# A change to a kernel

A Trainium2 kernel in Tile. Each change is traced through the code before it is run; then its result is given, and at the end why.

## The inputs

From the reference program:

~~~python
D_MODEL = 1024
BATCH = 1
SEQ = 512
DEPTH = 1
GRID_W = 64
CTX_LEN = 256
EPS = 1e-6
ROPE_THETA = 10000.0
V_HEAD_DIM = 128
QK_NOPE_DIM = 128
QK_ROPE_DIM = 64
Q_LORA_RANK = 256
KV_LORA_RANK = 256
MLA_HEADS = D_MODEL // (2 * V_HEAD_DIM)
MLA_WIDTH = MLA_HEADS * V_HEAD_DIM
QK_HEAD_DIM = QK_NOPE_DIM + QK_ROPE_DIM
Q_BLOCK = 128
HGRN_KEY_DIM = 128
HGRN_VAL_DIM = 128
HGRN_HEADS = D_MODEL // (2 * HGRN_VAL_DIM)
HGRN_WIDTH = HGRN_HEADS * HGRN_KEY_DIM
CHUNK = 64
MIX_WIDTH = MLA_WIDTH + HGRN_HEADS * HGRN_VAL_DIM
IN_SIZES = (Q_LORA_RANK, KV_LORA_RANK, QK_ROPE_DIM,
            HGRN_WIDTH, HGRN_WIDTH, HGRN_WIDTH, HGRN_WIDTH, HGRN_WIDTH)
IN_COLS = sum(IN_SIZES)
D_FF = -(-8 * D_MODEL // (3 * 256)) * 256
kernel_name = "hymba_mla_hgrn2_dit_block"
_drawn_inputs = setup_inputs
def setup_inputs(seed: int = 0) -> dict:
    key = jax.random.key(seed)
    ks = jax.random.split(key, 24)
    def nrm(k, shape, scale):
        return jax.random.normal(k, shape, jnp.float32) * scale
    def gain(k, shape):
        return 1.0 + nrm(k, shape, 0.05)
    return {
        "x": nrm(ks[0], (BATCH, SEQ, D_MODEL), 1.0),
        "c": nrm(ks[1], (BATCH, D_MODEL), 1.0),
        "ctx": nrm(ks[2], (BATCH, CTX_LEN, D_MODEL), 1.0),
        "c_ctx": nrm(ks[3], (D_MODEL,), 1.0),
        "w_mod": nrm(ks[4], (DEPTH, D_MODEL, 6 * D_MODEL), 0.5 * D_MODEL ** -0.5),
        "b_mod": nrm(ks[5], (DEPTH, 6 * D_MODEL), 0.02),
        "g_norm_mix": gain(ks[6], (DEPTH, D_MODEL)),
        "g_norm_ffn": gain(ks[7], (DEPTH, D_MODEL)),
        "w_in": nrm(ks[8], (DEPTH, D_MODEL, IN_COLS), D_MODEL ** -0.5),
        "g_q_norm": gain(ks[9], (DEPTH, Q_LORA_RANK)),
        "w_uq": nrm(ks[10], (DEPTH, Q_LORA_RANK, MLA_HEADS * QK_HEAD_DIM), Q_LORA_RANK ** -0.5),
        "g_kv_norm": gain(ks[11], (DEPTH, KV_LORA_RANK)),
        "w_ukv": nrm(ks[12], (DEPTH, KV_LORA_RANK, MLA_HEADS * (QK_NOPE_DIM + V_HEAD_DIM)), KV_LORA_RANK ** -0.5),
        "lb_fwd": nrm(ks[13], (DEPTH + 1, HGRN_WIDTH), 0.1),
        "lb_bwd": nrm(ks[14], (DEPTH + 1, HGRN_WIDTH), 0.1),
        "g_hgrn_norm": gain(ks[15], (DEPTH, HGRN_VAL_DIM)),
        "w_out": nrm(ks[16], (DEPTH, MIX_WIDTH, D_MODEL), MIX_WIDTH ** -0.5),
        "w_gate": nrm(ks[17], (DEPTH, D_MODEL, D_FF), D_MODEL ** -0.5),
        "w_up": nrm(ks[18], (DEPTH, D_MODEL, D_FF), D_MODEL ** -0.5),
        "w_down": nrm(ks[19], (DEPTH, D_FF, D_MODEL), D_FF ** -0.5),
        "g_final": gain(ks[20], (D_MODEL,)),
    }
def setup_inputs(seed=0):
    import zlib
    import numpy as np
    out = dict(_drawn_inputs(seed))
    spreads = {}
    factors = {'ctx': 5.502,
     'c_ctx': 2.919,
     'g_norm_mix': 3.839,
     'g_norm_ffn': 3.576,
     'g_q_norm': 8.0,
     'w_uq': 3.214,
     'g_kv_norm': 8.0,
     'lb_fwd': 7.306,
     'lb_bwd': 7.534,
     'g_hgrn_norm': 7.772}
    for name, (base, spread) in spreads.items():
        noise = np.random.default_rng([zlib.crc32(name.encode()), seed]).standard_normal(out[name].shape)
        drawn = base * np.exp(spread * noise) if base else spread * noise
        out[name] = __import__('jax').numpy.asarray(drawn.astype(out[name].dtype))
    for name, factor in factors.items():
        out[name] = (out[name] * factor).astype(out[name].dtype)
    return out
~~~

## The kernel

This version passes the check below.

~~~python
import math
from contextlib import ExitStack
import numpy as np
import concourse.bass as bass
import concourse.tile as tile
from concourse import mybir
from concourse._compat import with_exitstack
F32 = mybir.dt.float32
F32R = mybir.dt.float32r
I32 = mybir.dt.int32
AF = mybir.ActivationFunctionType
ALU = mybir.AluOpType
AX = mybir.AxisListType
P = 128
DM = 1024
KT = DM // P
NL = 512
NC = 256
NT = NL + NC
NH = 4
CH = 64
NCH = NL // CH
DFF = 2816
FT = DFF // P
EPS = 1e-6
SCALE = 1.0 / math.sqrt(192.0)
UNIT = 1024
NW_IN = 25
VC = {}
_off = 0
for _n, _w in (("c", 8), ("cc", 8), ("bmod", 48), ("gmix", 8), ("gffn", 8), ("gq", 2),
               ("gkv", 2), ("lb", 16), ("gon", 1), ("gfin", 8)):
    VC[_n] = (_off, _off + _w)
    _off += _w
NVEC = _off
CC = {}
_off = 0
for _n, _w in (("ident", 128), ("sel", 2), ("cos", 512), ("sin", 512)):
    CC[_n] = (_off, _off + _w)
    _off += _w
NCST = _off
@with_exitstack
def block_kernel(ctx: ExitStack, tc: tile.TileContext, xT, ctxT, vec, cin, cst, msk, rst, wm, wmt, wi, wqkv, wo, wgu, wd, out):
    nc = tc.nc
    def pool(name, side, bufs=1):
        return tc.alloc_tile_pool(name=name, bufs=bufs, side=side, reuse_waits="tile")
    psum = ctx.enter_context(tc.tile_pool(name="psum", bufs=4, space=bass.MemoryType.PSUM))
    uid = [0]
    def nm(s):
        uid[0] += 1
        return f"{s}_{uid[0]}"
    def big():
        return psum.tile([P, 2, 512], F32, tag="big", name=nm("big"), bufs=2)
    def sm():
        return psum.tile([P, 512], F32, tag="sm", name=nm("sm"), bufs=4)
    L0 = pool("L0", "left")
    cs = L0.tile([P, NCST], F32, name="cs")
    vc = L0.tile([P, NVEC], F32, name="vc")
    ones = L0.tile([P, P], F32, name="ones")
    epst = L0.tile([P, 1], F32, name="epst")
    nc.sync.dma_start(vc, vec)
    nc.vector.memset(ones, 1.0)
    nc.vector.memset(epst, EPS)
    epst2 = L0.tile([P, 1], F32, name="epst2")
    def V(name):
        a, b = VC[name]
        return vc[:, a:b]
    def C(name):
        a, b = CC[name]
        return cs[:, a:b]
    ident = C("ident")
    units = []
    for u in range(NW_IN):
        units.append(("wi", wi[u], UNIT))
    for u in range(4):
        units.append(("wqkv", wqkv[u], UNIT))
    for u in range(8):
        units.append(("wo", wo[u], UNIT))
    for u in range(2 * FT):
        units.append(("wgu", wgu[u], UNIT))
    for n in range(KT):
        for part in range(3):
            w = UNIT if part < 2 else DFF - 2 * UNIT
            units.append(("wd", wd[n][:, part * UNIT : part * UNIT + w], w))
    made = []
    stage = {"pool": L0, "f": 3, "s": 3}
    def make_unit(i):
        kind, src, w = units[i]
        f = L0.tile([P, UNIT], F32, tag="wf", name=nm("wf"), bufs=3)
        nc.sync.dma_start(f[:, :w], src)
        if kind == "wo" and i >= WO0 + 4:
            hi = stage["pool"].tile([P, UNIT], F32R, tag="rh", name=nm("rh"), bufs=4)
            lo = stage["pool"].tile([P, UNIT], F32R, tag="rl", name=nm("rl"), bufs=4)
        elif i == GU0 + 3:
            hi = N2.tile([P, UNIT], F32R, tag="xh", name=nm("xh"), bufs=1)
            lo = N2.tile([P, UNIT], F32R, tag="xl", name=nm("xl"), bufs=1)
        else:
            hi = L0.tile([P, UNIT], F32R, tag="wh", name=nm("wh"), bufs=3)
            lo = L0.tile([P, UNIT], F32R, tag="wl", name=nm("wl"), bufs=3)
        nc.scalar.copy(hi[:, :w], f[:, :w])
        nc.vector.tensor_sub(lo[:, :w], f[:, :w], hi[:, :w].bitcast(F32))
        made.append((hi, lo))
    WO0 = NW_IN + 4
    GU0 = WO0 + 8
    WD0 = GU0 + 2 * FT
    def prefetch(n):
        while len(made) < min(n, len(units)):
            make_unit(len(made))
    def unit(i, ahead=2):
        prefetch(i + 1 + ahead)
        return made[i]
    def mm3(o, L, R, start, stop):
        (lh, ll), (rh, rl) = L, R
        nc.tensor.matmul(o, lh, rh, start=start, stop=False, skip_group_check=True)
        nc.tensor.matmul(o, lh, rl, start=False, stop=False, skip_group_check=True)
        nc.tensor.matmul(o, ll, rh, start=False, stop=stop, skip_group_check=True)
    def sl(t, f):
        return f(t[0]), f(t[1])
    side = []
    def tick(n=1):
        for _ in range(n):
            for g in list(side[:3]):
                if next(g, 1):
                    side.remove(g)
    def drain():
        while side:
            tick()
    def rstd_sums(sqs, ntok):
        nb = ntok // P
        pss = sm()
        for b in range(nb):
            for j, s in enumerate(sqs):
                nc.tensor.matmul(pss[:, 2 * b : 2 * b + 2], s[:, b * P : (b + 1) * P], ones[:, 0:2],
                                 start=(j == 0), stop=(j == len(sqs) - 1), skip_group_check=True)
        return pss[:, 0 : 2 * nb : 2], nb
    def newton(r, t, v, n):
        for _ in range(n):
            nc.vector.tensor_mul(t, r, r)
            nc.vector.scalar_tensor_tensor(t, t, -0.5, v, op0=ALU.mult, op1=ALU.mult)
            nc.vector.scalar_tensor_tensor(r, t, 1.5, r, op0=ALU.add, op1=ALU.mult)
    def rstd_cols(tp, sums, dim, fast=False):
        src, n = sums
        v = tp.tile([P, 4], F32, tag="rs_v", name=nm("rsv"), bufs=2)[:, :n]
        t = tp.tile([P, 4], F32, tag="rs_t", name=nm("rst"), bufs=2)[:, :n]
        r = tp.tile([P, 4], F32, tag="rs_r", name=nm("rsr"), bufs=2)[:, :n]
        if fast:
            nc.scalar.activation(r, src, AF.Sqrt, bias=epst, scale=1.0 / dim)
            nc.vector.tensor_scalar(v, src, 1.0 / dim, EPS, op0=ALU.mult, op1=ALU.add)
            nc.vector.reciprocal(r, r)
            newton(r, t, v, 1)
        else:
            i = tp.tile([P, 4], I32, tag="rs_i", name=nm("rsi"), bufs=2)[:, :n]
            nc.vector.tensor_scalar(v, src, 1.0 / dim, EPS, op0=ALU.mult, op1=ALU.add)
            nc.vector.tensor_scalar(i, v.bitcast(I32), 1, None, op0=ALU.arith_shift_right)
            nc.vector.tensor_scalar(r.bitcast(I32), i, -1.0, float(0x5F3759DF), op0=ALU.mult, op1=ALU.add)
            newton(r, t, v, 3)
        return r, n
    def rstd_diag(tp, cols):
        r, nb = cols
        dg = tp.tile([P, 4, P], F32, tag="rs_d", name=nm("rsd"), bufs=1)
        for b in range(nb):
            if b % 2:
                nc.scalar.activation(dg[:, b, :], ident, AF.Copy, scale=r[:, b : b + 1])
            else:
                nc.vector.tensor_scalar(dg[:, b, :], ident, r[:, b : b + 1], None, op0=ALU.mult)
        return dg, nb
    def rstd_spread(diag):
        dg, nb = diag
        pb = sm()
        for b in range(nb):
            nc.tensor.matmul(pb[:, b * P : (b + 1) * P], ones, dg[:, b, :], start=True, stop=True,
                             skip_group_check=True)
        return pb
    def rstd_bcast(tp, sqs, ntok, dim, fast=False):
        return rstd_spread(rstd_diag(tp, rstd_cols(tp, rstd_sums(sqs, ntok), dim, fast)))
    D = pool("D", "right")
    onh = D.tile([P, NH, NL], F32R, name="onh")
    onl = D.tile([P, NH, NL], F32R, name="onl")
    shg = D.tile([P, NH, NL], F32, name="shg")
    scb = D.tile([P, DM], F32, name="scb")
    E = pool("E", "right")
    cqh = E.tile([P, 2, NL], F32R, name="cqh")
    cql = E.tile([P, 2, NL], F32R, name="cql")
    ckh = E.tile([P, 2, NT], F32R, name="ckh")
    ckl = E.tile([P, 2, NT], F32R, name="ckl")
    B = pool("B", "right")
    hh = B.tile([P, KT, NL], F32R, name="hh")
    hl = B.tile([P, KT, NL], F32R, name="hl")
    gh = B.tile([P, KT, NC], F32R, name="gh")
    gl = B.tile([P, KT, NC], F32R, name="gl")
    A = pool("A", "right")
    xs = A.tile([P, KT, NL], F32, name="xs")
    xc = A.tile([P, KT, NC], F32, name="xc")
    csil = L0.tile([P, KT, 32], F32, name="csil")
    nc.gpsimd.memset(csil, 0.0)
    ce = A.tile([P, 16], F32, name="ce")
    nc.sync.dma_start(cs[:, : CC["cos"][0]], cst[:, : CC["cos"][0]])
    for k in range(KT):
        nc.sync.dma_start(xs[:, k, :], xT[:, k, :])
    def load_wm(u):
        f = A.tile([P, UNIT], F32, tag="wm", name=nm("wm"), bufs=4)
        nc.sync.dma_start(f, wm[u])
        return f
    wms = [load_wm(0), load_wm(1)]
    for k in range(0, KT, 4):
        nc.sync.dma_start(xc[:, k : k + 4, :], ctxT[:, k : k + 4, :])
    prefetch(1)
    wms += [load_wm(2), load_wm(3)]
    nc.scalar.activation(ce, vc[:, 0:16], AF.Exp, scale=-1.0)
    nc.vector.tensor_scalar(ce, ce, 1.0, None, op0=ALU.add)
    nc.vector.reciprocal(ce, ce)
    nc.vector.tensor_mul(csil[:, :, 0:1], vc[:, 0:8].rearrange("p (k o) -> p k o", o=1),
                         ce[:, 0:8].rearrange("p (k o) -> p k o", o=1))
    nc.vector.tensor_mul(csil[:, :, 1:2], vc[:, 8:16].rearrange("p (k o) -> p k o", o=1),
                         ce[:, 8:16].rearrange("p (k o) -> p k o", o=1))
    lb = L0.tile([P, 8], F32, name="lb")
    oml = L0.tile([P, 8], F32, name="oml")
    noml = L0.tile([P, 8], F32, name="noml")
    lm = A.tile([P, 8], F32, name="lm")
    l0 = A.tile([P, 8], F32, name="l0")
    l1 = A.tile([P, 8], F32, name="l1")
    lbv = V("lb")
    nc.vector.tensor_max(lm, lbv[:, 0:8], lbv[:, 8:16])
    nc.vector.tensor_sub(l0, lbv[:, 0:8], lm)
    nc.vector.tensor_sub(l1, lbv[:, 8:16], lm)
    nc.scalar.activation(l0, l0, AF.Exp)
    nc.scalar.activation(l1, l1, AF.Exp)
    nc.vector.tensor_add(l1, l0, l1)
    nc.vector.reciprocal(l1, l1)
    nc.vector.tensor_mul(lb, l0, l1)
    nc.vector.tensor_scalar(oml, lb, -1.0, 1.0, op0=ALU.mult, op1=ALU.add)
    nc.vector.tensor_scalar(noml, lb, 1.0, None, op0=ALU.subtract)
    dummy = A.tile([P, 1], F32, name="dummy")
    nc.scalar.activation(dummy, epst, AF.Sqrt)
    acl = A.tile([P, NL], F32, name="acl")
    acc = A.tile([P, NC], F32, name="acc")
    for k in range(KT):
        sq_ = A.tile([P, NL], F32, tag="t512", name=nm("sql"), bufs=2) if k else acl
        nc.scalar.activation(sq_, xs[:, k, :], AF.Square)
        if k:
            nc.vector.tensor_add(acl, acl, sq_)
    rl, rc = acl, acc
    def modvec(k):
        ps = sm()
        for j in range(2):
            f = wms[2 * k + j]
            for kk in range(4):
                g = kk
                nc.tensor.matmul(ps[32 * g : 32 * g + 32, :256], csil[:, 4 * j + kk, :], f[:, kk * 256 : (kk + 1) * 256],
                                 start=(j == 0), stop=(j == 1), skip_group_check=True, tile_position=(0, 32 * g))
            if 2 * k + j + 4 < 2 * KT:
                wms.append(load_wm(2 * k + j + 4))
        sb = A.tile([P, 256], F32, tag="modsb", name=nm("modsb"), bufs=2)
        nc.vector.tensor_copy(sb, ps[:, :256])
        return sb
    def modsel(k, sb):
        p2 = sm()
        for j in range(2):
            nc.tensor.matmul(p2[:, 2 * j : 2 * j + 2], sb[:, j * P : (j + 1) * P], C("sel"), start=True, stop=True,
                             skip_group_check=True)
        ab = A.tile([P, 4], F32, tag="ab", name=nm("ab"), bufs=3)
        nc.vector.tensor_scalar(ab[:, 0:2], p2[:, 0:2], bm[:, 8 + k : 9 + k], 1.0, op0=ALU.add, op1=ALU.add)
        nc.vector.tensor_scalar(ab[:, 0:2], ab[:, 0:2], V("gmix")[:, k : k + 1], None, op0=ALU.mult)
        nc.vector.tensor_scalar(ab[:, 2:4], p2[:, 2:4], bm[:, k : k + 1], None, op0=ALU.add)
        return ab
    def make_h(src, r, n, k, ab, j, oh, ol):
        t = A.tile([P, n], F32, tag=f"t{n}", name=nm("tl"), bufs=2)
        nc.vector.scalar_tensor_tensor(t, src[:, k, :], ab[:, j : j + 1], r, op0=ALU.mult, op1=ALU.mult)
        nc.scalar.activation(oh[:, k, :], t, AF.Identity, bias=ab[:, 2 + j : 3 + j])
        nc.vector.scalar_tensor_tensor(ol[:, k, :], t, ab[:, 2 + j : 3 + j], oh[:, k, :].bitcast(F32), op0=ALU.add,
                                       op1=ALU.subtract)
    bm = V("bmod")
    Cv = pool("Cv", "left")
    vt = Cv.tile([P, 6, 512], F32, name="vt")
    sb = modvec(0)
    pb = rstd_bcast(A, [acl], NL, DM, fast=True)
    ab = modsel(0, sb)
    make_h(xs, pb, NL, 0, ab, 0, hh, hl)
    nc.scalar.copy(rl, pb)
    for k in range(KT):
        sq_ = A.tile([P, NC], F32, tag="t256", name=nm("sqc"), bufs=2) if k else acc
        nc.scalar.activation(sq_, xc[:, k, :], AF.Square)
        if k:
            nc.vector.tensor_add(acc, acc, sq_)
    pb = rstd_bcast(A, [acc], NC, DM, fast=True)
    nc.scalar.copy(rc, pb[:, :NC])
    make_h(xc, rc, NC, 0, ab, 1, gh, gl)
    g0 = [big(), big()]
    g0c = [sm(), sm()]
    vacc = [g0[0][:, 0, :], g0[0][:, 1, :], g0[1][:, 0, :], g0[1][:, 1, :], g0c[0], g0c[1]]
    nxt = modvec(1)
    for k in range(KT):
        w = unit(k // 2, 1)
        if k + 1 < KT:
            abn = modsel(k + 1, nxt)
            make_h(xs, rl, NL, k + 1, abn, 0, hh, hl)
            make_h(xc, rc, NC, k + 1, abn, 1, gh, gl)
        R = sl(w, lambda t: t[:, (k % 2) * 512 : (k % 2) * 512 + 512])
        for tt in range(6):
            if tt < 4:
                L = (hh[:, k, tt * P : (tt + 1) * P], hl[:, k, tt * P : (tt + 1) * P])
            else:
                L = (gh[:, k, (tt - 4) * P : (tt - 3) * P], gl[:, k, (tt - 4) * P : (tt - 3) * P])
            mm3(vacc[tt], L, R, k == 0, k == KT - 1)
            if tt == 2 and k + 2 < KT:
                nxt = modvec(k + 2)
    for tt in range(6):
        if tt % 2:
            nc.scalar.copy(vt[:, tt, :], vacc[tt])
        else:
            nc.vector.tensor_copy(vt[:, tt, :], vacc[tt])
    A.release()
    mod = L0.tile([P, 4, 8], F32, name="mod")
    nc.sync.dma_start(scb, cin.rearrange("(o c) -> o c", o=1).to_broadcast([P, DM]))
    scs = shg.rearrange("p h t -> p (h t)")[:, :DM]
    nc.scalar.activation(scs, scb, AF.Sigmoid)
    nc.vector.tensor_mul(scb, scb, scs)
    scx = cs[:, CC["cos"][0] : CC["cos"][0] + DM]
    def late_mod(i):
        sc = scb if i < 24 else scx
        f = L0.tile([P, UNIT], F32, tag="wf", name=nm("wl"), bufs=3)
        nc.sync.dma_start(f, wmt[i])
        nc.vector.scalar_tensor_tensor(f, f, 1.0, sc, op0=ALU.mult, op1=ALU.mult,
                                       accum_out=mod[:, i // 8, i % 8 : i % 8 + 1])
        if i % 8 == 7:
            nc.vector.tensor_add(mod[:, i // 8, :], mod[:, i // 8, :], bm[:, 16 + i - 7 : 17 + i])
    HG = pool("HG", "left")
    mk = HG.tile([P, 2, P], I32, name="mk")
    reset = HG.tile([P, 528], F32, name="reset")
    nc.sync.dma_start(reset, rst)
    nc.sync.dma_start(mk, msk)
    nc.sync.dma_start(cs[:, CC["cos"][0] :], cst[:, CC["cos"][0] :])
    fx = []
    for j in range(2):
        t = HG.tile([P, NC + 2], F32, name=f"fx{j}")
        nc.gpsimd.memset(t, 1.0)
        fx.append(t)
    am = []
    for j in range(2):
        t = HG.tile([P, 4, P], F32, name=f"am{j}")
        nc.gpsimd.memset(t, 0.0)
        am.append(t)
    zc = HG.tile([P, NC], F32, name="zc")
    nc.gpsimd.memset(zc, 0.0)
    zr = HG.tile([P, P], F32R, name="zr")
    nc.gpsimd.memset(zr.bitcast(F32), 0.0)
    def project(u, lat=True, ctx_=True, ahead=2):
        w = unit(u, ahead)
        ps = big()
        for k in range(KT):
            L = sl(w, lambda t: t[:, k * P : (k + 1) * P])
            if lat:
                mm3(ps[:, 0, :], L, (hh[:, k, :], hl[:, k, :]), k == 0, k == KT - 1)
            if ctx_:
                mm3(ps[:, 1, :NC], L, (gh[:, k, :], gl[:, k, :]), k == 0, k == KT - 1)
            if k in ((2, 5) if ctx_ else (3,)):
                tick()
        return ps.rearrange("p a b -> p (a b)")
    HU = 4
    def gates(h, d):
        ps = project(HU + 4 * h + d)
        sg = HG.tile([P, NT], F32, tag="sg", name=nm("sg"), bufs=2)
        nc.scalar.activation(sg, ps[:, :NT], AF.Sigmoid)
        return sg
    def hgrn_q(h):
        ps = project(HU + 4 * h + 2, ctx_=False)
        q = HG.tile([P, NL], F32, tag="q", name=nm("q"), bufs=2)
        nc.scalar.copy(q, ps[:, :NL])
        return q
    dirs = {}
    done = {-1}
    def hgrn_dir(h, d, sg, q):
        while h - 1 not in done:
            yield
        col = d * 4 + h
        lbs, oms, nos = lb[:, col : col + 1], oml[:, col : col + 1], noml[:, col : col + 1]
        s3 = sg[:, :NL].rearrange("p (c t) -> p c t", t=CH)
        G = HG.tile([P, 2, NCH, 33], F32, tag="G", name=nm("G"), bufs=1)
        nc.scalar.activation(G[:, 0], s3[:, :, 32::-1], AF.Identity, scale=oms, bias=lbs)
        nc.scalar.activation(G[:, 1], s3[:, :, 31:64], AF.Identity, scale=oms, bias=lbs)
        fc = fx[d]
        nc.scalar.activation(fc[:, 1 : NC + 1], sg[:, NL:NT], AF.Identity, scale=oms, bias=lbs)
        kk = HG.tile([P, NT], F32, tag="kk", name=nm("kk"), bufs=2)
        nc.vector.tensor_scalar(kk, sg, 1.0, nos, op0=ALU.subtract, op1=ALU.mult)
        S = HG.tile([P, 2, NCH, 33], F32, tag="S", name=nm("S"), bufs=2)
        nc.vector.tensor_tensor_scan(S.rearrange("p a c t -> p (a c t)"), G.rearrange("p a c t -> p (a c t)"),
                                     reset, 1.0, op0=ALU.mult, op1=ALU.max)
        I = G
        nc.vector.reciprocal(I, S)
        W = HG.tile([P, NC], F32, tag="W", name=nm("W"), bufs=1)
        if d == 0:
            nc.vector.tensor_tensor_scan(W[:, ::-1], fc[:, 2 : NC + 2][:, ::-1], zc, 1.0, op0=ALU.mult, op1=ALU.max)
        else:
            nc.vector.tensor_tensor_scan(W, fc[:, 0:NC], zc, 1.0, op0=ALU.mult, op1=ALU.max)
        kc = kk[:, NL:NT]
        nc.vector.tensor_mul(kc, kc, W)
        yield
        pt2 = sm()
        cT = HG.tile([P, 2, P], F32, tag="cT", name=nm("cT"), bufs=1)
        for j in range(2):
            nc.tensor.transpose(pt2[:, j * P : (j + 1) * P], kk[:, NL + j * P : NL + (j + 1) * P], ident)
        nc.scalar.copy(cT.rearrange("p j t -> p (j t)"), pt2[:, : 2 * P])
        qt = HG.tile([P, NCH, CH], F32, tag="qt", name=nm("qt"), bufs=2)
        q3 = q.rearrange("p (c t) -> p c t", t=CH)
        k3 = kk[:, :NL].rearrange("p (c t) -> p c t", t=CH)
        if d == 0:
            nc.vector.tensor_mul(k3[:, :, 0:32], k3[:, :, 0:32], S[:, 0, :, 31::-1])
            nc.vector.tensor_mul(k3[:, :, 32:64], k3[:, :, 32:64], I[:, 1, :, 1:33])
            nc.vector.tensor_mul(qt[:, :, 0:32], q3[:, :, 0:32], I[:, 0, :, 31::-1])
            nc.vector.tensor_mul(qt[:, :, 32:64], q3[:, :, 32:64], S[:, 1, :, 1:33])
            eref, elast = S[:, 0, :, 32], S[:, 1, :, 32]
        else:
            nc.vector.tensor_mul(k3[:, :, 0:32], k3[:, :, 0:32], I[:, 0, :, 32:0:-1])
            nc.vector.tensor_mul(k3[:, :, 32:64], k3[:, :, 32:64], S[:, 1, :, 0:32])
            nc.vector.tensor_mul(qt[:, :, 0:32], q3[:, :, 0:32], S[:, 0, :, 32:0:-1])
            nc.vector.tensor_mul(qt[:, :, 32:64], q3[:, :, 32:64], I[:, 1, :, 0:32])
            eref, elast = S[:, 1, :, 32], S[:, 0, :, 32]
        qf = qt.rearrange("p c t -> p (c t)")
        yield
        pt = sm()
        kT = HG.tile([P, 4, P], F32, tag="kT", name=nm("kT"), bufs=1)
        for j in range(4):
            nc.tensor.transpose(pt[:, j * P : (j + 1) * P], kk[:, j * P : (j + 1) * P], ident)
        nc.scalar.copy(kT.rearrange("p j t -> p (j t)"), pt)
        pa = sm()
        nc.tensor.matmul(pa, zr, hh[:, 0, :], start=True, stop=False, skip_group_check=True)
        for j in range(4):
            for g in range(4):
                t0, n = (0, 64) if (g % 2) == d else (32 * (1 - d), 32)
                t0 += j * P + (g // 2) * CH
                s0 = j * P + g * 32
                nc.tensor.matmul(pa[32 * g : 32 * g + 32, t0 : t0 + n], kk[:, s0 : s0 + 32], qf[:, t0 : t0 + n],
                                 start=False, stop=True, skip_group_check=True, tile_position=(0, 32 * g))
        nc.vector.copy_predicated(am[d], mk[:, d : d + 1, :].to_broadcast([P, 4, P]),
                                  pa.rearrange("p (j t) -> p j t", t=P))
        yield
        order = list(range(NCH)) if d == 0 else list(range(NCH - 1, -1, -1))
        vh = vt[:, :, h * P : (h + 1) * P]
        U = HG.tile([P, NCH, P], F32, tag="U", name=nm("U"), bufs=2)
        kv = [sm(), sm()]
        where = {}
        for j in range(2):
            nc.tensor.matmul(kv[1 - d][:, :P], cT[:, j, :], vh[:, 4 + j, :], start=(j == 0), stop=(j == 1),
                             skip_group_check=True)
        where[None] = kv[1 - d][:, :P]
        for par in ((1 - d), d):
            for i, c in enumerate([c for c in order[: NCH - 1] if c % 2 == par]):
                i += par == 1 - d
                t = kv[par][:, i * P : (i + 1) * P]
                r0 = par * CH
                nc.tensor.matmul(t, kT[r0 : r0 + CH, c // 2, :], vh[r0 : r0 + CH, c // 2, :], start=True, stop=True,
                                 skip_group_check=True)
                where[c] = t
        for i in range(NCH):
            cn = order[i]
            t = where[None if i == 0 else order[i - 1]]
            if i == 0:
                nc.vector.tensor_scalar(U[:, cn, :], t, eref[:, cn : cn + 1], None, op0=ALU.mult)
            else:
                c = order[i - 1]
                st = HG.tile([P, P], F32, tag="st", name=nm("st"), bufs=2)
                nc.vector.tensor_add(st, t, U[:, c, :])
                nc.vector.tensor_scalar(U[:, cn, :], st, elast[:, c : c + 1], eref[:, cn : cn + 1], op0=ALU.mult,
                                        op1=ALU.mult)
            if i == 3:
                yield
        dirs[h, d] = (qt, U)
    def hgrn_out(h):
        while (h, 0) not in dirs or (h, 1) not in dirs:
            yield
        a2 = HG.tile([P, 4, P], F32, tag="a2", name=nm("a2"), bufs=1)
        nc.gpsimd.tensor_add(a2, am[0], am[1])
        yield
        yield
        po = sm()
        for j in range(4):
            nc.tensor.matmul(po[:, j * P : (j + 1) * P], vt[:, j, h * P : (h + 1) * P], a2[:, j, :], start=True,
                             stop=False, skip_group_check=True)
            for c in (2 * j, 2 * j + 1):
                for d in range(2):
                    qt, U = dirs[h, d]
                    nc.tensor.matmul(po[:, c * CH : (c + 1) * CH], U[:, c, :], qt[:, c, :], start=False,
                                     stop=(c == 2 * j + 1 and d == 1), skip_group_check=True)
        done.add(h)
        oc = shg[:, h, :]
        sq = HG.tile([P, NL], F32, tag="rs_d", name=nm("sq"), bufs=1)
        nc.scalar.activation(sq, po, AF.Square)
        nc.vector.scalar_tensor_tensor(oc, po, V("gon")[:, 0:1], shg[:, h, :], op0=ALU.mult, op1=ALU.mult)
        yield
        sums = rstd_sums([sq], NL)
        dg = rstd_diag(HG, rstd_cols(HG, sums, P))
        yield
        yield
        pr = rstd_spread(dg)
        nc.vector.tensor_mul(oc, oc, pr)
        nc.scalar.copy(onh[:, h, :], oc)
        nc.vector.tensor_sub(onl[:, h, :], oc, onh[:, h, :].bitcast(F32))
    def hg_unit(h):
        ps = project(HU + 4 * h + 3, ctx_=False)
        nc.scalar.activation(shg[:, h, :], ps[:, :NL], AF.Sigmoid)
        nc.vector.tensor_mul(shg[:, h, :], ps[:, :NL], shg[:, h, :])
    def mla_norm(raw, g, n, oh, ol):
        sqs = []
        for j in range(2):
            q = HG.tile([P, NT], F32, tag="kk", name=nm("msq"), bufs=2)
            nc.scalar.activation(q[:, :n], raw[j][:, :n], AF.Square)
            sqs.append(q)
        yield
        for a in range(0, n, 512):
            w = min(512, n - a)
            sums = rstd_sums([t[:, a : a + w] for t in sqs], w)
            dg = rstd_diag(HG, rstd_cols(HG, sums, 256))
            yield
            yield
            pb = rstd_spread(dg)
            for j in range(2):
                nc.vector.scalar_tensor_tensor(raw[j][:, a : a + w], raw[j][:, a : a + w], g[:, j : j + 1],
                                               pb[:, :w], op0=ALU.mult, op1=ALU.mult)
                nc.scalar.copy(oh[:, j, a : a + w], raw[j][:, a : a + w])
                nc.vector.tensor_sub(ol[:, j, a : a + w], raw[j][:, a : a + w], oh[:, j, a : a + w].bitcast(F32))
    def mla_kpe():
        ps = project(CKU + 4)
        m = HG.tile([P, NL], F32, tag="U", name=nm("kpm"), bufs=2)
        nc.vector.tensor_mul(m[0:64, :], ps[0:64, :NL], C("cos")[0:64, :])
        nc.vector.tensor_mul(m[64:128, :], ps[64:128, :NL], C("sin")[64:128, :])
        m2 = HG.tile([P, NL], F32, tag="qt", name=nm("kpm"), bufs=2)
        nc.scalar.copy(m2[0:64, :], m[64:128, :])
        nc.vector.tensor_add(kr[0:64, :NL], m[0:64, :], m2[0:64, :])
        nc.scalar.copy(kr[0:64, NL:NT], ps[0:64, NL:NT])
    CKU = HU + 16
    kr = E.tile([P, NT], F32, name="kr")
    nm_ = [0]
    def mods(n):
        for _ in range(n):
            if nm_[0] < 24:
                late_mod(nm_[0])
                nm_[0] += 1
    for h in range(NH):
        s0 = gates(h, 0)
        tick()
        s1 = gates(h, 1)
        tick()
        q = hgrn_q(h)
        tick()
        mods(1)
        hg_unit(h)
        tick()
        mods(1)
        side += [hgrn_dir(h, 0, s0, q), hgrn_dir(h, 1, s1, q), hgrn_out(h)]
    raw = []
    for j in range(2):
        ps = project(CKU + j)
        t = HG.tile([P, NT], F32, tag="sg", name=nm("ckr"), bufs=2)
        nc.scalar.copy(t, ps[:, :NT])
        raw.append(t)
        tick()
        mods(1)
    side.append(mla_norm(raw, V("gkv"), NT, ckh, ckl))
    raw = []
    for j in range(2):
        ps = project(CKU + 2 + j, ctx_=False)
        t = HG.tile([P, NL], F32, tag="q", name=nm("cqr"), bufs=2)
        nc.scalar.copy(t[:, :NL], ps[:, :NL])
        raw.append(t)
        tick()
        mods(1)
    mods(1)
    side.append(mla_norm(raw, V("gq"), NL, cqh, cql))
    mla_kpe()
    drain()
    B.release()
    HG.release()
    Cv.release()
    Fp = pool("F", "left")
    qnh = Fp.tile([P, NH, NL], F32R, name="qnh")
    qnl = Fp.tile([P, NH, NL], F32R, name="qnl")
    qs = Fp.tile([P, NH, NL], F32R, name="qs")
    knh = Fp.tile([P, NH, NT], F32R, name="knh")
    knl = Fp.tile([P, NH, NT], F32R, name="knl")
    krh = Fp.tile([P, NT], F32R, name="krh")
    krl = Fp.tile([P, NT], F32R, name="krl")
    vh = Fp.tile([P, 6, 512], F32R, name="vh")
    vl = Fp.tile([P, 6, 512], F32R, name="vl")
    G_ = pool("G", "left")
    QU = NW_IN
    wv = unit(QU)
    wk = unit(QU + 1)
    wq_r = unit(QU + 2, 1)
    wq_n = unit(QU + 3, 0)
    half = lambda w, k: (w[0][:, k * 512 : k * 512 + 512], w[1][:, k * 512 : k * 512 + 512])
    def make_k(h):
        ps = big()
        for k in range(2):
            L = sl(half(wk, k), lambda t: t[:, h * P : (h + 1) * P])
            mm3(ps[:, 0, :], L, (ckh[:, k, :NL], ckl[:, k, :NL]), k == 0, k == 1)
            mm3(ps[:, 1, :NC], L, (ckh[:, k, NL:], ckl[:, k, NL:]), k == 0, k == 1)
        f = ps.rearrange("p a b -> p (a b)")[:, :NT]
        nc.scalar.copy(knh[:, h, :], f)
        nc.vector.tensor_sub(knl[:, h, :], f, knh[:, h, :].bitcast(F32))
    def make_q(h):
        ps = sm()
        for k in range(2):
            L = sl(half(wq_n, k), lambda t: t[:, h * P : (h + 1) * P])
            mm3(ps, L, (cqh[:, k, :], cql[:, k, :]), k == 0, k == 1)
        nc.scalar.activation(qnh[:, h, :], ps, AF.Copy, scale=SCALE)
        nc.vector.scalar_tensor_tensor(qnl[:, h, :], ps, SCALE, qnh[:, h, :].bitcast(F32), op0=ALU.mult,
                                       op1=ALU.subtract)
    def make_qr(p):
        pa, pb = sm(), sm()
        for k in range(2):
            for j, ps in enumerate((pa, pb)):
                c0 = p * 256 + j * P
                L = sl(half(wq_r, k), lambda t: t[:, c0 : c0 + P])
                mm3(ps, L, (cqh[:, k, :], cql[:, k, :]), k == 0, k == 1)
        m1 = G_.tile([P, NT], F32, tag="pp", name=nm("m1"), bufs=3)[:, :NL]
        m2 = G_.tile([P, NT], F32, tag="pp", name=nm("m2"), bufs=3)[:, :NL]
        nc.vector.scalar_tensor_tensor(m1, pa, SCALE, C("cos"), op0=ALU.mult, op1=ALU.mult)
        nc.vector.scalar_tensor_tensor(m2, pb, SCALE, C("sin"), op0=ALU.mult, op1=ALU.mult)
        nc.vector.tensor_add(m1, m1, m2)
        for j in range(2):
            h = 2 * p + j
            a, b = (slice(0, 64), slice(64, 128)) if j == 0 else (slice(64, 128), slice(0, 64))
            nc.scalar.copy(qs[a, h, :], m1[a, :])
            nc.vector.tensor_sub(qs[b, h, :], m1[a, :], qs[a, h, :].bitcast(F32))
    def make_v(tt):
        ps = sm()
        for k in range(2):
            mm3(ps, (ckh[:, k, tt * P : (tt + 1) * P], ckl[:, k, tt * P : (tt + 1) * P]), half(wv, k), k == 0, k == 1)
        nc.scalar.copy(vh[:, tt, :], ps)
        nc.vector.tensor_sub(vl[:, tt, :], ps, vh[:, tt, :].bitcast(F32))
    def wout_mm(ps, n, ks, a, w):
        u = unit(WO0 + n, 2)
        for k in ks:
            L = sl(u, lambda t: t[:, k * P : (k + 1) * P])
            R = (omh[:, k, a : a + w], oml_[:, k, a : a + w]) if k < 4 else (onh[:, k - 4, a : a + w], onl[:, k - 4, a : a + w])
            mm3(ps[:, :w], L, R, k == 4, k == 3)
    def wout_a(n):
        ps = sm()
        wout_mm(ps, n, range(4, 8), 0, NL)
        return ps
    def scores(h, t):
        ps = big()
        qsl = slice(t * P, (t + 1) * P)
        a = slice(0, 64) if h % 2 == 0 else slice(64, 128)
        passes = [(qnh[:, h, qsl], knh[:, h, :]), (qnh[:, h, qsl], knl[:, h, :]), (qnl[:, h, qsl], knh[:, h, :]),
                  (qs[:, h, qsl], krh), (qs[a, h, qsl], krl[a, :])]
        for i, (L, R) in enumerate(passes):
            nc.tensor.matmul(ps[:, 0, :], L, R[:, :NL], start=(i == 0), stop=(i == 4), skip_group_check=True)
            nc.tensor.matmul(ps[:, 1, :NC], L, R[:, NL:], start=(i == 0), stop=(i == 4), skip_group_check=True)
        f = ps.rearrange("p a b -> p (a b)")[:, :NT]
        st = G_.tile([P, 4], F32, tag="ast", name=nm("ast"), bufs=4)
        nc.vector.tensor_reduce(st[:, 0:1], f, AX.X, ALU.max, negate=True)
        p = G_.tile([P, NT], F32, tag="pp", name=nm("pp"), bufs=3)
        nc.scalar.activation(p, f, AF.Exp, bias=st[:, 0:1], accum_out=st[:, 1:2])
        nc.vector.reciprocal(st[:, 2:3], st[:, 1:2])
        nc.vector.tensor_scalar(p, p, st[:, 2:3], None, op0=ALU.mult)
        return p
    def transp(h, t, p, pth, ptl):
        qsl = slice(t * P, (t + 1) * P)
        for a, n in ((0, 4), (4, 2)):
            ps = sm()
            for j in range(n):
                nc.tensor.transpose(ps[:, j * P : (j + 1) * P], p[:, (a + j) * P : (a + j + 1) * P], ident)
            f = ps[:, : n * P].rearrange("p (j t) -> p j t", t=P)
            nc.scalar.copy(pth[:, a : a + n, qsl], f)
            nc.vector.tensor_sub(ptl[:, a : a + n, qsl], f, pth[:, a : a + n, qsl].bitcast(F32))
    def pv(h, pth, ptl):
        ps = sm()
        for j in range(6):
            c = slice(h * P, (h + 1) * P)
            mm3(ps, (vh[:, j, c], vl[:, j, c]), (pth[:, j, :], ptl[:, j, :]), j == 0, j == 5)
        nc.scalar.copy(omh[:, h, :], ps)
        nc.vector.tensor_sub(oml_[:, h, :], ps, omh[:, h, :].bitcast(F32))
    for tt in range(6):
        make_v(tt)
    make_k(0)
    make_qr(0)
    make_q(0)
    nc.scalar.copy(krh[0:64, :], kr[0:64, :])
    nc.scalar.copy(krh[64:128, :], kr[0:64, :])
    nc.vector.tensor_sub(krl[0:64, :], kr[0:64, :], krh[0:64, :].bitcast(F32))
    nc.vector.tensor_sub(krl[64:128, :], kr[0:64, :], krh[0:64, :].bitcast(F32))
    make_qr(1)
    for h in range(1, NH):
        make_k(h)
        make_q(h)
    E.release()
    OM = pool("OM", "right")
    omh = OM.tile([P, NH, NL], F32R, name="omh")
    oml_ = OM.tile([P, NH, NL], F32R, name="oml")
    seq = [(h, t) for h in range(NH) for t in range(4)]
    pt_of = {}
    ps_of = [scores(*seq[0]), scores(*seq[1])]
    late = None
    for i in range(len(seq)):
        if i + 2 < len(seq):
            ps_of.append(scores(*seq[i + 2]))
        mods(1)
        if late is not None:
            pv(late, *pt_of[late])
            late = None
        h, t = seq[i]
        if t == 0:
            pt_of[h] = (G_.tile([P, 6, NL], F32R, tag="pth", name=nm("pth"), bufs=1),
                        G_.tile([P, 6, NL], F32R, tag="ptl", name=nm("ptl"), bufs=1))
        if i == len(seq) - 1:
            mods(24)
            wps = [wout_a(0)]
        transp(h, t, ps_of[i], *pt_of[h])
        if t == 3:
            late = h
    wps.append(wout_a(1))
    pv(late, *pt_of[late])
    G_.release()
    Fp.release()
    X1 = pool("X1", "left")
    x1 = X1.tile([P, KT, NL], F32, name="x1")
    H2 = pool("H2", "left")
    h2h = H2.tile([P, KT, NL], F32R, name="h2h")
    h2l = H2.tile([P, KT, NL], F32R, name="h2l")
    N2 = pool("N2", "left")
    W3 = pool("W3", "left")
    stage["pool"] = W3
    nc.sync.dma_start(x1, xT)
    msc = L0.tile([P, 8], F32, name="msc")
    nc.vector.scalar_tensor_tensor(msc, mod[:, 2, :], 1.0, V("gffn"), op0=ALU.add, op1=ALU.mult)
    sqa = {}
    def add_sq(key, src, n):
        if n == 0:
            t = N2.tile([P, 256], F32, tag=f"sqa{key}", name=nm("sqa"), bufs=1)
            sqa[key] = [t]
            nc.scalar.activation(t, src, AF.Square)
        else:
            t = N2.tile([P, 256], F32, tag="sqt", name=nm("sqt"), bufs=4)
            nc.scalar.activation(t, src, AF.Square)
            if n < KT - 1:
                nc.vector.tensor_add(sqa[key][0], sqa[key][0], t)
            else:
                sqa[key].append(t)
    def wout(n, a, w):
        if n < len(wps):
            ps = wps[n]
        else:
            ps = sm()
            wout_mm(ps, n, range(4, 8), a, w)
        wout_mm(ps, n, range(0, 4), a, w)
        nc.vector.scalar_tensor_tensor(x1[:, n, a : a + w], ps[:, :w], mod[:, 0, n : n + 1], x1[:, n, a : a + w],
                                       op0=ALU.mult, op1=ALU.add)
        for b in range(a, a + w, 256):
            add_sq(b, x1[:, n, b : b + 256], n)
    def norm2(a):
        w = 256
        dg = rstd_diag(N2, rstd_cols(N2, rstd_sums(sqa[a], w), DM, fast=True))
        yield
        pb = rstd_spread(dg)
        for n in range(KT):
            t = N2.tile([P, 256], F32, tag="n2", name=nm("n2"), bufs=2)
            nc.vector.scalar_tensor_tensor(t, x1[:, n, a : a + w], msc[:, n : n + 1], pb[:, :w], op0=ALU.mult,
                                           op1=ALU.mult)
            s = mod[:, 1, n : n + 1]
            nc.scalar.activation(h2h[:, n, a : a + w], t, AF.Identity, bias=s)
            nc.vector.scalar_tensor_tensor(h2l[:, n, a : a + w], t, s, h2h[:, n, a : a + w].bitcast(F32), op0=ALU.add,
                                           op1=ALU.subtract)
    for n in range(4):
        wout(n, 0, NL)
    for n in range(4, KT):
        wout(n, 0, 256)
    for n in range(4, KT):
        wout(n, 256, 256)
        if n == 4:
            side.append(norm2(0))
        tick()
    nc.vector.tensor_copy(scx, scb)
    OM.release()
    D.release()
    W3.release()
    side.append(norm2(256))
    FF = pool("FF", "left")
    ah = FF.tile([P, FT, NL], F32R, name="ah")
    al = FF.tile([P, FT, NL], F32R, name="al")
    def gu_mm(ps, j, u, a, w):
        for k in range(KT):
            L = sl(u, lambda t: t[:, k * P : (k + 1) * P])
            mm3(ps[:, j, a : a + w], L, (h2h[:, k, a : a + w], h2l[:, k, a : a + w]), k == 0, k == KT - 1)
    def gu_act(n, ps):
        sg = FF.tile([P, NL], F32, tag="sgl", name=nm("sgl"), bufs=2)
        nc.scalar.activation(sg, ps[:, 0, :], AF.Silu)
        nc.vector.tensor_mul(sg, sg, ps[:, 1, :])
        nc.scalar.copy(ah[:, n, :], sg)
        nc.vector.tensor_sub(al[:, n, :], sg, ah[:, n, :].bitcast(F32))
    us = [unit(GU0 + i, 3 - i) for i in range(4)]
    pp = [big(), big()]
    for n in range(2):
        for j in range(2):
            gu_mm(pp[n], j, us[2 * n + j], 0, 256)
            tick()
    drain()
    sqa.clear()
    for n in range(2):
        for j in range(2):
            gu_mm(pp[n], j, us[2 * n + j], 256, 256)
        gu_act(n, pp[n])
    for n in range(2, FT):
        ps = big()
        for j in range(2):
            gu_mm(ps, j, unit(GU0 + 2 * n + j), 0, NL)
        gu_act(n, ps)
        if 2 <= n < 10:
            late_mod(22 + n)
    def ffn_down(n, a, w):
        us = [unit(WD0 + 3 * n + j, 2 - j) for j in range(3)]
        ps = sm()
        for k in range(FT):
            L = sl(us[k // 8], lambda t: t[:, (k % 8) * P : (k % 8 + 1) * P])
            mm3(ps[:, :w], L, (ah[:, k, a : a + w], al[:, k, a : a + w]), k == 0, k == FT - 1)
            if k % 8 == 7:
                tick()
        nc.vector.scalar_tensor_tensor(x1[:, n, a : a + w], ps[:, :w], mod[:, 3, n : n + 1], x1[:, n, a : a + w],
                                       op0=ALU.mult, op1=ALU.add)
        for b in range(a, a + w, 256):
            add_sq(b, x1[:, n, b : b + 256], n)
    nc.scalar.activation(epst2, epst, AF.Sqrt)
    def final(a):
        w = 256
        dg = rstd_diag(N2, rstd_cols(N2, rstd_sums(sqa[a], w), DM, fast=True))
        yield
        pb = rstd_spread(dg)
        for n in range(KT):
            nc.vector.scalar_tensor_tensor(x1[:, n, a : a + w], x1[:, n, a : a + w], V("gfin")[:, n : n + 1],
                                           pb[:, :w], op0=ALU.mult, op1=ALU.mult)
            if n % 2:
                e = nc.sync if n % 4 == 1 else nc.scalar
                e.dma_start(out[a // 256, :, n - 1 : n + 1, :], x1[:, n - 1 : n + 1, a : a + w])
    for n in range(KT - 1):
        ffn_down(n, 0, NL)
    ffn_down(KT - 1, 0, 256)
    side.append(final(0))
    ffn_down(KT - 1, 256, 256)
    side.append(final(256))
    drain()
    FF.release()
    N2.release()
    H2.release()
    X1.release()
    L0.release()
def _shape_constants():
    c = np.zeros((P, NCST), np.float32)
    c[:, CC["ident"][0] : CC["ident"][1]] = np.eye(P, dtype=np.float32)
    inv = (1.0 / (np.float32(10000.0) ** (np.arange(0, 32, 2, dtype=np.float32) / np.float32(32)))).astype(np.float32)
    n = np.arange(NL)
    ang = np.concatenate([(n // 64).astype(np.float32)[:, None] * inv, (n % 64).astype(np.float32)[:, None] * inv], 1)
    cos, sin = np.cos(ang.astype(np.float64)), np.sin(ang.astype(np.float64))
    for d in range(64):
        a, i = d // 32, d % 32
        f = a * 16 + i % 16
        sg = -1.0 if i < 16 else 1.0
        for r in (d, d + 64):
            c[r, CC["cos"][0] : CC["cos"][1]] = cos[:, f]
            c[r, CC["sin"][0] : CC["sin"][1]] = sg * sin[:, f]
    r = np.zeros((16, 33), np.float32)
    r[:, 0] = 1.0
    rst = np.ascontiguousarray(np.broadcast_to(r.reshape(1, -1), (P, 528)))
    a = CC["sel"][0]
    for p in range(P):
        if p % 32 < 2:
            c[p, a + p % 32] = 1.0
    s, t = np.meshgrid(np.arange(P), np.arange(P), indexing="ij")
    same = (s // CH) == (t // CH)
    m = np.zeros((P, 2, P), np.int32)
    m[:, 0, :] = same & (s <= t)
    m[:, 1, :] = same & (s >= t)
    return c, m, rst
def _tiles(w):
    k, n = w.shape
    return w.reshape(k // P, P, n // P, P).transpose(2, 1, 0, 3).reshape(n // P, P, k)
def kernel(**inputs):
    import concourse.bacc as bacc
    from concourse.bass_utils import run_bass_kernel_spmd
    f = {k: np.asarray(v) for k, v in inputs.items()}
    ct = np.ascontiguousarray
    w_in, w_mod = f["w_in"][0], f["w_mod"][0]
    kt = lambda w: w.reshape(KT, P, -1).transpose(1, 0, 2)
    col = lambda v: v.reshape(-1, P).T
    arr = {}
    arr["xT"] = ct(kt(f["x"][0].T))
    arr["ctxT"] = ct(kt(f["ctx"][0].T))
    arr["vec"] = ct(np.concatenate([
        col(f["c"][0]), col(f["c_ctx"]), col(f["b_mod"][0]), col(f["g_norm_mix"][0]), col(f["g_norm_ffn"][0]),
        col(f["g_q_norm"][0]), col(f["g_kv_norm"][0]),
        col(f["lb_fwd"][0]), col(f["lb_bwd"][0]), col(f["lb_fwd"][1]), col(f["lb_bwd"][1]),
        col(f["g_hgrn_norm"][0]), col(f["g_final"])], axis=1))
    arr["cin"] = ct(f["c"][0])
    arr["cst"], arr["msk"], arr["rst"] = _shape_constants()
    mods = kt(w_mod)
    wm = []
    for k in range(KT):
        g = np.concatenate([mods[:, :, DM + k * P : DM + (k + 1) * P], mods[:, :, k * P : (k + 1) * P]], axis=2)
        wm += [g[:, 0:4].reshape(P, UNIT), g[:, 4:8].reshape(P, UNIT)]
    arr["wm"] = ct(np.stack(wm))
    arr["wmt"] = ct(w_mod[:, 2 * DM :].T.reshape(32, P, DM))
    names = ("cq", "ckv", "kpe", "hq", "hi", "hg", "ff", "fb")
    sizes = (256, 256, 64, 512, 512, 512, 512, 512)
    offs = np.cumsum((0,) + sizes)
    part = {n: w_in[:, offs[i] : offs[i + 1]] for i, n in enumerate(names)}
    hi = kt(part["hi"])
    wi = [hi[:, 2 * j : 2 * j + 2].reshape(P, UNIT) for j in range(4)]
    tl = {n: _tiles(part[n]) for n in ("cq", "ckv", "hq", "hg", "ff", "fb")}
    for h in range(NH):
        wi += [tl["ff"][h], tl["fb"][h], tl["hq"][h], tl["hg"][h]]
    swap = np.arange(64) ^ 16
    kp = part["kpe"]
    wi += [tl["ckv"][0], tl["ckv"][1], tl["cq"][0], tl["cq"][1], _tiles(np.concatenate([kp, kp[:, swap]], axis=1))[0]]
    arr["wi"] = ct(np.stack(wi))
    wq = f["w_uq"][0].reshape(2, P, NH, 192).transpose(1, 0, 2, 3)
    wkv = f["w_ukv"][0].reshape(2, P, NH, 256).transpose(1, 0, 2, 3)
    rp = wq[..., 128:]
    rs = rp[..., swap]
    rr = np.concatenate([rp[:, :, 0:2].reshape(P, 2, P), rs[:, :, 0:2].reshape(P, 2, P),
                         rp[:, :, 2:4].reshape(P, 2, P), rs[:, :, 2:4].reshape(P, 2, P)], axis=2)
    arr["wqkv"] = ct(np.stack([wkv[..., 128:].reshape(P, UNIT), wkv[..., :128].reshape(P, UNIT),
                               rr.reshape(P, UNIT), wq[..., :128].reshape(P, UNIT)]))
    arr["wo"] = ct(_tiles(f["w_out"][0]))
    wg, wu = _tiles(f["w_gate"][0]), _tiles(f["w_up"][0])
    arr["wgu"] = ct(np.stack([wg, wu], axis=1).reshape(2 * FT, P, UNIT))
    arr["wd"] = ct(_tiles(f["w_down"][0]))
    nc = bacc.Bacc("TRN2", target_bir_lowering=False, num_devices=1)
    args, feed = [], {}
    for name, a in arr.items():
        feed[f"in_{name}_dram"] = a
        args.append(nc.dram_tensor(f"in_{name}_dram", a.shape, mybir.dt.from_np(a.dtype), kind="ExternalInput").ap())
    args.append(nc.dram_tensor("out_0_dram", (2, P, KT, 256), F32, kind="ExternalOutput").ap())
    with tile.TileContext(nc) as tc:
        block_kernel(tc, *args)
    r = run_bass_kernel_spmd(nc, [feed], core_ids=[0])
    o = r.results[0]["out_0_dram"]
    return ct(o.transpose(0, 3, 2, 1).reshape(1, NL, DM))
~~~

## The check

Each version is built for the chip and then run in the instruction-level simulator with its race detector on. The run must end, and the outputs must be finite and agree with the reference within bounds. A version can fail by a data race, a semaphore race, a deadlock, NaN or inf, wrong values, a read of memory that it has not written, or a refusal by the build. The simulator fills memory that was never written with NaN and refuses most reads of bytes that still belong to an earlier tile. Tile gives a tile its slot at its first write; tiles of one tag take their slots in the order in which the code first writes them, while other ready work may be reordered; a deadlock over slots is found when the kernel is built. The race detector takes semaphore waits and drains, with what follows from them, as order. Queue order serves between TensorE's matmuls and transposes, except in the row-tile case below; on another engine it does not order a compute instruction's write after an earlier compute instruction's read, whatever the distance. It also counts as data races, when nothing orders them, two engines on one PSUM bank and 32-partition quadrant, reads included; two matmuls from different row tiles of one tiling mode into one bank and quadrant; and two Pool instructions in which different Q7 cores both read or both write the same 16 partitions, the cores being counted from each operand's start partition. A wait on an engine's compute instruction covers its earlier compute instructions. Most reads of SBUF or PSUM bytes last written under another tensor's name are refused, padding included.

## Change 1, to the kernel above

~~~diff
--- before.py
+++ after.py
@@ -191,7 +191,7 @@
     A = pool("A", "right")
     xs = A.tile([P, KT, NL], F32, name="xs")
     xc = A.tile([P, KT, NC], F32, name="xc")
-    csil = L0.tile([P, KT, 32], F32, name="csil")
+    csil = A.tile([P, KT, 32], F32, name="csil")
     nc.gpsimd.memset(csil, 0.0)
     ce = A.tile([P, 16], F32, name="ce")
     nc.sync.dma_start(cs[:, : CC["cos"][0]], cst[:, : CC["cos"][0]])
@@ -356,14 +356,14 @@
             if k in ((2, 5) if ctx_ else (3,)):
                 tick()
         return ps.rearrange("p a b -> p (a b)")
-    HU = 4
+    HU = 8
     def gates(h, d):
-        ps = project(HU + 4 * h + d)
+        ps = project(HU + 3 * h + d)
         sg = HG.tile([P, NT], F32, tag="sg", name=nm("sg"), bufs=2)
         nc.scalar.activation(sg, ps[:, :NT], AF.Sigmoid)
         return sg
     def hgrn_q(h):
-        ps = project(HU + 4 * h + 2, ctx_=False)
+        ps = project(HU + 3 * h + 2, ctx_=False)
         q = HG.tile([P, NL], F32, tag="q", name=nm("q"), bufs=2)
         nc.scalar.copy(q, ps[:, :NL])
         return q
@@ -474,31 +474,49 @@
         yield
         po = sm()
         for j in range(4):
-            nc.tensor.matmul(po[:, j * P : (j + 1) * P], vt[:, j, h * P : (h + 1) * P], a2[:, j, :], start=True,
-                             stop=False, skip_group_check=True)
-            for c in (2 * j, 2 * j + 1):
-                for d in range(2):
-                    qt, U = dirs[h, d]
-                    nc.tensor.matmul(po[:, c * CH : (c + 1) * CH], U[:, c, :], qt[:, c, :], start=False,
-                                     stop=(c == 2 * j + 1 and d == 1), skip_group_check=True)
+            t = po[:, j * P : (j + 1) * P]
+            nc.tensor.matmul(t, a2[:, j, :], vt[:, j, h * P : (h + 1) * P], start=True, stop=False,
+                             skip_group_check=True)
+            for d in range(2):
+                qt, U = dirs[h, d]
+                for g in range(2):
+                    c = 2 * j + g
+                    nc.tensor.matmul(t[g * CH : (g + 1) * CH, :], qt[:, c, :], U[:, c, :], start=False,
+                                     stop=(g == 1 and d == 1), skip_group_check=True, tile_position=(0, g * CH))
         done.add(h)
-        oc = shg[:, h, :]
-        sq = HG.tile([P, NL], F32, tag="rs_d", name=nm("sq"), bufs=1)
-        nc.scalar.activation(sq, po, AF.Square)
-        nc.vector.scalar_tensor_tensor(oc, po, V("gon")[:, 0:1], shg[:, h, :], op0=ALU.mult, op1=ALU.mult)
-        yield
-        sums = rstd_sums([sq], NL)
-        dg = rstd_diag(HG, rstd_cols(HG, sums, P))
-        yield
-        yield
-        pr = rstd_spread(dg)
-        nc.vector.tensor_mul(oc, oc, pr)
-        nc.scalar.copy(onh[:, h, :], oc)
-        nc.vector.tensor_sub(onl[:, h, :], oc, onh[:, h, :].bitcast(F32))
-    def hg_unit(h):
-        ps = project(HU + 4 * h + 3, ctx_=False)
-        nc.scalar.activation(shg[:, h, :], ps[:, :NL], AF.Sigmoid)
-        nc.vector.tensor_mul(shg[:, h, :], ps[:, :NL], shg[:, h, :])
+        sq = HG.tile([P, P], F32, tag="st", name=nm("osq"), bufs=2)
+        ss = HG.tile([P, 4], F32, tag="rs_s", name=nm("oss"), bufs=1)
+        for j in range(4):
+            nc.scalar.activation(sq, po[:, j * P : (j + 1) * P], AF.Square, accum_out=ss[:, j : j + 1])
+        rr, _ = rstd_cols(HG, (ss, 4), P)
+        w = HG.tile([P, 4, P], F32, tag="rs_d", name=nm("ow"), bufs=1)
+        for j in range(4):
+            nc.vector.scalar_tensor_tensor(w[:, j, :], po[:, j * P : (j + 1) * P], rr[:, j : j + 1],
+                                           shg[:, j, h * P : (h + 1) * P], op0=ALU.mult, op1=ALU.mult)
+        yield
+        yield
+        yield
+        pt = sm()
+        for j in range(4):
+            nc.tensor.transpose(pt[:, j * P : (j + 1) * P], w[:, j, :], ident)
+        gon = V("gon")[:, 0:1]
+        nc.scalar.activation(onh[:, h, :], pt, AF.Copy, scale=gon)
+        nc.vector.scalar_tensor_tensor(onl[:, h, :], pt, gon, onh[:, h, :].bitcast(F32), op0=ALU.mult,
+                                       op1=ALU.subtract)
+    def hg_pass():
+        acc = [big(), big()]
+        acc = [acc[0][:, 0, :], acc[0][:, 1, :], acc[1][:, 0, :], acc[1][:, 1, :]]
+        for u in range(4):
+            w = unit(4 + u)
+            for tt in range(4):
+                for kk in range(2):
+                    k = 2 * u + kk
+                    mm3(acc[tt], (hh[:, k, tt * P : (tt + 1) * P], hl[:, k, tt * P : (tt + 1) * P]),
+                        sl(w, lambda t: t[:, kk * 512 : kk * 512 + 512]), k == 0, k == KT - 1)
+                if u == 3:
+                    nc.scalar.activation(shg[:, tt, :], acc[tt], AF.Sigmoid)
+                    nc.vector.tensor_mul(shg[:, tt, :], acc[tt], shg[:, tt, :])
+            mods(2)
     def mla_norm(raw, g, n, oh, ol):
         sqs = []
         for j in range(2):
@@ -527,7 +545,7 @@
         nc.scalar.copy(m2[0:64, :], m[64:128, :])
         nc.vector.tensor_add(kr[0:64, :NL], m[0:64, :], m2[0:64, :])
         nc.scalar.copy(kr[0:64, NL:NT], ps[0:64, NL:NT])
-    CKU = HU + 16
+    CKU = HU + 12
     kr = E.tile([P, NT], F32, name="kr")
     nm_ = [0]
     def mods(n):
@@ -535,6 +553,7 @@
             if nm_[0] < 24:
                 late_mod(nm_[0])
                 nm_[0] += 1
+    hg_pass()
     for h in range(NH):
         s0 = gates(h, 0)
         tick()
@@ -543,8 +562,6 @@
         q = hgrn_q(h)
         tick()
         mods(1)
-        hg_unit(h)
-        tick()
         mods(1)
         side += [hgrn_dir(h, 0, s0, q), hgrn_dir(h, 1, s1, q), hgrn_out(h)]
     raw = []
@@ -902,11 +919,11 @@
     sizes = (256, 256, 64, 512, 512, 512, 512, 512)
     offs = np.cumsum((0,) + sizes)
     part = {n: w_in[:, offs[i] : offs[i + 1]] for i, n in enumerate(names)}
-    hi = kt(part["hi"])
-    wi = [hi[:, 2 * j : 2 * j + 2].reshape(P, UNIT) for j in range(4)]
-    tl = {n: _tiles(part[n]) for n in ("cq", "ckv", "hq", "hg", "ff", "fb")}
+    hi, hg = kt(part["hi"]), kt(part["hg"])
+    wi = [w[:, 2 * j : 2 * j + 2].reshape(P, UNIT) for w in (hi, hg) for j in range(4)]
+    tl = {n: _tiles(part[n]) for n in ("cq", "ckv", "hq", "ff", "fb")}
     for h in range(NH):
-        wi += [tl["ff"][h], tl["fb"][h], tl["hq"][h], tl["hg"][h]]
+        wi += [tl["ff"][h], tl["fb"][h], tl["hq"][h]]
     swap = np.arange(64) ^ 16
     kp = part["kpe"]
     wi += [tl["ckv"][0], tl["ckv"][1], tl["cq"][0], tl["cq"][1], _tiles(np.concatenate([kp, kp[:, swap]], axis=1))[0]]
~~~

### Trace

1. The diff, hunk by hunk.
 - `csil` ([P, 8, 32] F32, 1024 bytes per partition) moves from L0 to A.
 - `HU` becomes 8; gate and q units become `HU + 3 * h + ...`.
 - `hgrn_out`: `po` is built token-major with 64-column tiles. `rstd_sums`, `rstd_diag` and `rstd_spread` go; `osq` (tag `st`), `oss` (new tag `rs_s`), `ow` (tag `rs_d`, bufs=1), four transposes and three yields come in.
 - `hg_unit` goes; `hg_pass` fills `shg` token-major through two `big` tiles, with 8 `mods`.
 - `CKU = HU + 12`; the call of `hg_pass()` comes before the head loop, and one tick and one project per head go.
 - Host: `wi` gets four k-major `hg` units after `hi`, then three units per head.

2. `csil`. Writers: `nc.gpsimd.memset(csil, 0.0)` over the whole tile, then two column products. The only reader is `modvec`, last called for k=7, before `A.release()`. While A lives, L0 + A is unchanged in bytes; afterwards L0 is 1024 smaller, and `rs_s` adds one small padded tile to HG. Space does not grow.

3. Unit numbers. Host order: hi 0..3, hg 4..7, head h at 8+3h (ff, fb, hq), the last being 19; ckv 20, 21; cq 22, 23; kpe 24. That is 25 = `NW_IN`. `CKU` = 20, so `CKU + 4` = 24. `hg_pass` takes `unit(4 + u)`, 4..7. All agree.

4. `hg_pass` values. Unit 4+u holds k-tiles 2u and 2u+1, 512 columns each. Trip u=0, tt=0, kk=0: lhsT `hh[:, 0, 0:128]`, rhs `w[:, 0:512]`, start true. Middle trip u=2, kk=1: k=5, neither flag. Last: k=7, stop. The result is [token, 512 features], one full bank per tt, in four banks of the two `big` slots. At u=3 `shg[:, tt, :]` becomes acc times sigmoid(acc). The DVE product needs the ACT output, so the two readers of that bank are ordered, while PE goes on in another bank. `side` is empty here, and `vacc` was evacuated earlier in the code.

5. Does `scs`, a view of `shg`, clash? It is read by `nc.vector.tensor_mul(scb, scb, scs)` before; Tile tracks that read against the new write of `shg`. `mods` and `nm_` are bound before the call. The calls advance 8, then 8, then 5: 21, and attention reaches the cap of 24. Each i is still done once, with `scb`. The `wf` tiles of `late_mod` only need a DMA and one read each, so their slots turn over.

6. `po` mathematics. `a2[:, j, :]` as lhsT is [s, t] and `vt` is [s, v], giving [t, v]. `qt[:, c, :]` is [key, 64 t] and `U[:, c, :]` is [key, v], giving [64 t, v] for rows g*64. With c = 2j+g these are the right tokens. It is the transpose of the old product.

7. `has_written` bits for `po`. For j=0 the full matmul with start clears the bank and sets columns 0..127 in all quadrants; the four 64-row products add. For j=1 start clears the bits again, but j=0 is complete and its data stays: the Trainium skill's PSUM page says only bits are cleared. For j=3 the same. Output partitions 0..63 and 64..127 match column positions 0 and 64, with K=128, so the row tile is always the whole array. Matmuls start and finish in program order by the TensorE page, so the adds are ordered.

8. Normalization. `ss[:, j]` is the sum over v of po² per token; `rstd_cols(HG, (ss, 4), P)` reads four columns, all written by `accum_out`. `w` = po·rr·shg, with `shg[:, j, h*P:(h+1)*P]` holding token tile j and head h's features, as in step 4. The transpose gives [v, t], and `gon` is per v, so a per-partition scale is right. `onl` subtracts the rounded `onh` from pt·gon. DVE reads of `po` follow all four ACT squares through `rr`; DVE reads `pt` after ACT through `onh`. No two engines meet on the bank.

9. Can `ow` deadlock? It holds the single `rs_d` slot until transposes three ticks later, and those need a new `sm` tile. A `dg` of `mla_norm` whose spread comes before them in `sm` order would close a cycle. Ticks per head are now 3+3+2 = 8. Number ticks from the first after head 0 is appended. Head 0: stages 1..5, `a2` at 5, `po` and `w` at 7, `pt` at 10. Head 1 starts at 9, `w` at 15. Head 2: start 17, `w` at 23, `pt` at 26. Head 3: start 25, end 29, `w` at 31, `pt` at 34.

10. Two ckv projects spend ticks 25..30, then the kv norm is appended. Tick 31: `hgrn_out(3)` writes `po` and `w`, then the norm squares. Tick 32: norm sums and `dg`, which must wait for `w`. Tick 34: the snapshot is [out, norm], so `pt` comes before `pb` in `sm` order. The sequence of `sm` tiles is po, pss, pt, pb; none of them needs a fifth slot. `w` is released by the transposes, then `dg` is written, then the spread runs. The cycle does not close, though by one list position.

11. The later norm: kv's second `dg` at 34 follows its first spread; its spread at 36 precedes the q norm's `dg` at 36, since kv is earlier in `side`. Heads among themselves: `w` at 7, 15, 23, 31, each `pt` three ticks on. No overlap.

12. Other tags under the shorter period. `sg` of head 2 is written after tick 10, and head 1 reads its `sg` at 9; ckv's first after tick 26, head 3 reads at 25. `U` and `qt` of head h+1 come after `done`. The two `dir` stages take four `sm` at ticks 4, 12, 20 and 28; their second halves need no further `sm`, and no `pt` is open there. `osq` in `st` needs only squares to release. `kk` for kv is freed by the sums at 34, ahead of the q norm's squares at 35.

13. Weighing: the riskiest new access is `ow` in the one `rs_d` slot, closed by `hgrn_out(3)` standing before the norm in `side` at tick 34. Layout, units, bits and bank sharing all agree. The forecast is a pass, with residual doubt on the 64-wide column tile and the slot order.

Verdict before the run: it passes the check (chance of passing: 86 in 100).

### Result

The version passed the check.

## Why change 1 passed

A near version read memory that it had not written, or went out of bounds:

~~~text
RuntimeError: Attempt to read data for sbuf tensor shg_74 (id: 13) accessed memory that's uninitialized
~~~

From that version to this one (the hunks that bear on the fault; 4 others are left out):

~~~diff
--- before.py
+++ after.py
@@ -514,10 +514,8 @@
                     mm3(acc[tt], (hh[:, k, tt * P : (tt + 1) * P], hl[:, k, tt * P : (tt + 1) * P]),
                         sl(w, lambda t: t[:, kk * 512 : kk * 512 + 512]), k == 0, k == KT - 1)
-                if tt == 1:
-                    tick()
                 if u == 3:
                     nc.scalar.activation(shg[:, tt, :], acc[tt], AF.Sigmoid)
                     nc.vector.tensor_mul(shg[:, tt, :], acc[tt], shg[:, tt, :])
-            tick()
+            mods(2)
     def mla_norm(raw, g, n, oh, ol):
         sqs = []
@@ -556,4 +554,5 @@
                 late_mod(nm_[0])
                 nm_[0] += 1
+    hg_pass()
     for h in range(NH):
         s0 = gates(h, 0)
@@ -566,6 +565,4 @@
         mods(1)
         side += [hgrn_dir(h, 0, s0, q), hgrn_dir(h, 1, s1, q), hgrn_out(h)]
-        if h == 0:
-            hg_pass()
     raw = []
     for j in range(2):
~~~

The delicate point is who writes `shg` before `hgrn_out(0)` reads it. `w` takes `shg[:, j, h * P : (h + 1) * P]` for every j, so even head 0 needs all four token tiles. Here `hg_pass()` stands before the head loop and its ticks are gone, so `side` is empty until `shg` is complete. Tile then makes each read wait on the earlier traced write.

The near version called `hg_pass()` after head 0's generators were appended, and ticked inside it: at `if tt == 1` and after each u. Trips u=0 to 2 give six ticks. The seventh comes at u=3, tt=1, before that tile's `AF.Sigmoid`. `hgrn_out(0)` takes `a2` at tick 5 and reads `shg` at tick 7, when only `shg[:, 0, :]` has its gate.

The first 1024 columns had been filled through `scs`, so j=1 would find old finite values. Tiles 2 and 3 had no writer, and j=2 is likely the refused read. The message names only `shg_74`, not the reader.

The deciding rule comes from the code and the message: dependencies follow the order in which the code creates accesses, and a write traced later cannot supply an earlier read.

On a chip. No chip run of this version is shown, and a pass in the simulator leaves that open.

The trace in hindsight. The forecast was right. Steps 1 and 4 carried it: `hg_pass()` comes before the head loop and writes all four tiles of `shg`. Step 9 correctly puts `w` of head 0 at tick 7. No step joins these into a check of write before first read, and step 5 treats `scs` only as a clash; its cover of just half of `shg` went unremarked. The pass settles, for the simulator, the doubts on the single `rs_d` slot and the 64-column tiles.

To carry over. When a tensor's layout changes so that every consumer needs all of a producer's passes, count the generator ticks up to the first read and check that every slice has been written in code order by then. An earlier scratch view may cover only part of it.
